# A change to a kernel

A Trainium2 kernel in raw Bass. Each change is traced through the code before it is run; then its result is given, and at the end why.

## The inputs

From the reference program:

~~~python
D_MODEL = 1024
BATCH = 1
SEQ = 256
DEPTH = 2
DEC_BATCH = 1
DEC_SEQ = 32
PAST_LEN = 512
CHUNK = 64
HEAD_DIM = 64
A_HEADS = 4
IDX_HEADS = 8
IDX_DIM = 32
TOPK_MAX = 256
B_GROUPS = 4
B_CHUNK = 128
C_HEADS = 4
D_HEADS = 4
BRANCH_WIDTH = 4 * HEAD_DIM
N_BRANCH = 4
D_FF = 2816
CONV_W = 3
Q_BLOCK = 128
ROPE_THETA = 10000.0
EPS = 1e-6
F_BIAS_INIT = 2.0
IN_SIZES = (A_HEADS * HEAD_DIM, A_HEADS * HEAD_DIM, A_HEADS * HEAD_DIM,
            IDX_HEADS * IDX_DIM, IDX_DIM, IDX_HEADS,
            B_GROUPS * HEAD_DIM, B_GROUPS * HEAD_DIM,
            C_HEADS * HEAD_DIM, C_HEADS * HEAD_DIM, C_HEADS * HEAD_DIM, C_HEADS,
            D_HEADS * HEAD_DIM, D_HEADS * HEAD_DIM, D_HEADS * HEAD_DIM)
IN_COLS = sum(IN_SIZES)
kernel_name = 'hybrid_streaming_encoder_step'
~~~

The reference program's inputs, by name, type and shape:

~~~text
x_prompt: float32 [1, 256, 1024]
x_sample: float32 [1, 32, 1024]
cache_a_k: float32 [2, 1, 512, 4, 64]
cache_a_v: float32 [2, 1, 512, 4, 64]
cache_a_kidx: float32 [2, 1, 512, 32]
cache_c_k: float32 [2, 1, 512, 4, 64]
cache_c_v: float32 [2, 1, 512, 4, 64]
cache_c_logf: float32 [2, 1, 512, 4]
cache_d_k: float32 [2, 1, 512, 4, 64]
cache_d_v: float32 [2, 1, 512, 4, 64]
state_ffn_conv: float32 [2, 1, 2, 5632]
c_prompt: float32 [1, 1024]
c_sample: float32 [1, 1024]
norm1_g: float32 [2, 1024]
norm2_g: float32 [2, 1024]
w_mod: float32 [2, 1024, 6144]
b_mod: float32 [2, 6144]
w_in: float32 [2, 1024, 3116]
f_bias: float32 [2, 4]
lnv_g: float32 [2, 256]
lnv_b: float32 [2, 256]
w_spatial: float32 [2, 4, 128, 128]
b_spatial: float32 [2, 4, 128]
w_branch: float32 [2, 4, 256, 1024]
w_gate: float32 [2, 1024, 4096]
b_gate: float32 [2, 4096]
w_out: float32 [2, 1024, 1024]
w_up: float32 [2, 1024, 5632]
w_conv: float32 [2, 3, 5632]
b_conv: float32 [2, 5632]
w_down: float32 [2, 2816, 1024]
final_g: float32 [1024]
~~~

## The kernel

This version passes the check below. Parts that the changes do not touch are left out, as marked.

~~~python
from contextlib import ExitStack
import concourse.bass as bass
from concourse import mybir
F32 = mybir.dt.float32
F32R = mybir.dt.float32r
ALU = mybir.AluOpType
ACT = mybir.ActivationFunctionType
X = mybir.AxisListType.X
P = 128
DM = 1024
DEPTH = 2
TP, TS = 256, 32
T = TP + TS
PAST = 512
# ... lines 15 to 19 left out
KT = DM // P
# ... lines 21 to 25 left out
INADMISSIBLE = -1e38
TAKEN = -3e38
AQI, AKI, MISC, BU, BV, DQ, DK, DV, AQ, AK, AV, CQ, CK, CV = 0, 2, 3, 4, 6, 8, 10, 12, 14, 16, 18, 20, 22, 24
# ... lines 29 to 36 stand in the diff
F_AT, W_AT = 64, 96
PIECE = 1024
NMOD = 48
MOD_A = 16
# ... lines 41 to 46 stand in the diff
DOWN_SPLIT = (8, 7, 7)
BR_BANKS = (2, 3, 4, 6, 7)
IN_CHUNKS = ((0, 1), (1, 3), (3, 5), (5, 7), (7, 8), (8, 8))
# ... lines 50 to 53 left out
TILES = [("in", t) for t in range(NIN) if t != AKI]
# ... lines 55 to 72 left out
def slot_of(tile):
    return tile[1] if tile[0] == "in" else NIN + KT * tile[1] + tile[2]
# ... lines 75 to 102 left out
NSPLIT = Q_DOWN + KT * 3
NPIECE = NMOD + NSPLIT
NSTEP = NSPLIT - 1
RING = 4
# ... lines 107 to 130 left out
CC = T + 2
GAP = 2 + TP
UPB, SILB, PRODB = 0, 4, 6
def encoder(nc, x_fm, mod_first, mod_vecs, c_fm, stream, vecs, consts, final_g, keys_t, vals, kidx_t, logf_past, w_sp_t,
            y_fm, o_proj, o_ki, o_vb, o_logf, o_conv):
    with ExitStack() as ctx:
        top = [0]
        def place(name, shape, dt, at=None):
            size = 4
            for n in shape[1:]:
                size *= n
            size = (size + 31) // 32 * 32
            off = top[0] if at is None else at
            if at is None:
                top[0] = off + size
                assert top[0] <= 224 * 1024 - 64, (name, top[0])
            return nc.alloc_sbuf_tensor_at(name, shape, dt, offset=off), off, size
        base = (nc.sbuf_base + 31) // 32 * 32
        top[0] = base
        raw, _, _ = place("raw", [P, RING, PIECE], F32)
        whi, _, _ = place("whi", [P, RING, PIECE], F32R)
        wlo, _, _ = place("wlo", [P, RING, PIECE], F32R)
        cst, _, _ = place("cst", [P, NCONST], F32)
        vec, _, _ = place("vec", [P, NVEC], F32)
        x, _, _ = place("x", [P, KT, T], F32)
        work, work_at, _ = place("work", [P, KT, T], F32)
        hh, _, _ = place("hh", [P, KT, CC], F32R)
        hl, _, _ = place("hl", [P, KT, CC], F32R)
        oh, _, _ = place("oh", [P, KT, CC], F32R)
        ol, _, _ = place("ol", [P, KT, CC], F32R)
        proj, proj_at, proj_n = place("proj", [P, NIN, T], F32)
        gates, gates_at, gates_n = place("gates", [P, 4 * KT, T], F32)
        kvk, kv_at, _ = place("kvk", [P, 2, PAST], F32)
        kvv, _, _ = place("kvv", [P, 4, 2 * P], F32)
        mraw, _, _ = place("mraw", [P, 2, PIECE], F32)
        kix, kix_at, _ = place("kix", [P, PAST], F32)
        wsp, wsp_at, _ = place("wsp", [P, 4, P], F32)
        mod_rows, _, _ = place("mod_rows", [P, 4 * P], F32, at=wsp_at)
        first, _, n = place("first", [P, MOD_A, PIECE], F32, at=proj_at)
# ... lines 170 to 176 stand in the diff
        at = [gates_at]
        def scratch(name, shape):
            t, off, n = place(name, shape, F32, at=at[0])
            at[0] += n
            assert at[0] <= gates_at + gates_n, name
# ... lines 182 to 186 left out
        sums_m, _, n = place("merged", [P, KT, T], F32, at=merged_at)
        assert n <= at[0] - merged_at
# ... lines 189 to 193 left out
        fr8 = scratch("fr8", [P, TP + PAST + TS])
        gb_at = at[0]
# ... lines 196 to 201 stand in the diff
        cpad, _, _ = place("cpad", [P, 32 * (KT + 1)], F32)
        sel, _, _ = place("sel", [P, 32], F32)
        quarters, _, _ = place("quarters", [P, 4], F32)
        w_rows, _, _ = place("w_rows", [P, 2, TS], F32)
        positive, _, n = place("positive", [P, 2, PAST + TS], F32, at=work_at)
        assert n <= KT * T * 4
        mod, _, _ = place("mod", [P, NMOD, 2], F32)
        mvec, _, _ = place("mvec", [P, DEPTH * NMV], F32)
        norm_a, _, _ = place("norm_a", [P, 2, KT, 2], F32)
        d_new, _, _ = place("d_new", [TS, 2, P], F32, at=kix_at)
        tail, _, _ = place("tail", [P, 2 * FT, 2, 2], F32)
# ... lines 213 to 218 stand in the diff
        def sem(name):
            return ctx.enter_context(nc.semaphore(name))
        per_layer = {}
        def signal(name, n):
            per_layer[name] = n
            return sem(name)
        raw_loaded = [sem(f"raw_loaded{s}") for s in range(RING)]
        bank_free = [sem(f"bank_free{b}") for b in range(2)]
        TILES2 = (DOWN_TILE + KT) // 2
        start_loaded = sem("start_loaded")
        consts_loaded = sem("consts_loaded")
        y_stored = sem("y_stored")
# ... lines 231 to 237 left out
        first_loaded = [sem(f"first_loaded{i}") for i in range(MOD_A_PAIRS)]
        scale_known = sem("scale_known")
        first_gap = sem("first_gap")
        c_loaded, x_loaded = sem("c_loaded"), sem("x_loaded")
        mod_loaded = signal("mod_loaded", 2 * 16 * MOD_PAIRS)
        mod_read = signal("mod_read", MOD_PAIRS)
        hi_ready = signal("hi_ready", NSTEP)
        lo_ready = signal("lo_ready", NSTEP)
        piece_done = signal("piece_done", NSTEP + 24)
# ... lines 247 to 263 left out
        roped = signal("roped", 7)
# ... lines 265 to 325 left out
        silued = signal("silued", FT)
        product_ready = signal("product_ready", FT)
        fah_ready = signal("fah_ready", FT)
# ... lines 329 to 334 stand in the diff
        start_at["squares_added"] = KT
        start_at.update(mod_read=MOD_A_PAIRS, rows_taken=2, rows_turned=2, mod_ready=2, uh_ready=KT, ul_ready=KT)
        settled = sem("settled")
        def upto(l, signal, k=None):
            n = per_layer[signal.name]
            return l * n + ((n if k is None else k) + start_at.get(signal.name, 0))
        def taken(l, tiles):
            return l * TILES2 + (tiles + 1)
        def slot_for(l, piece):
            return (l * NSTEP + piece) % RING
        def loaded(l, piece, more=0):
# ... lines 346 to 352 stand in the diff
                return q + 1
            if q >= S_OUT:
                return q + 1 + 24
            return last_tile(q) + 1
        def split_at(n):
            return [q for q in range(AHEAD, S_OUT + AHEAD) if max(done(q - RING), 0) == n]
# ... lines 359 to 367 left out
        def _(sp):
            rounds = stream.rearrange("l (r s) p n -> l r s p n", s=2)
            sp.dma_start(cmod[:, :, 0:2], c_fm).then_inc(c_loaded, 16)
            def load_first(a, b):
                for i in range(a, b):
                    sp.dma_start(first[:, i, :], mod_first[i]).then_inc(first_loaded[i // 2], 16)
            sp.dma_start(x[:], x_fm).then_inc(x_loaded, 16)
            sp.dma_start(cst[:, 0:EARLY_CONST], consts[:, 0:EARLY_CONST]).then_inc(start_loaded, 16)
            sp.dma_start(mvec[:], mod_vecs[:, 0:DEPTH * NMV]).then_inc(start_loaded, 16)
            load_first(MOD_A // 2, MOD_A)
            load_first(0, MOD_A // 2)
            for l in range(DEPTH):
                def load_piece(q):
                    slot = slot_for(l, q)
                    if l or q >= RING:
                        sp.wait_ge(lo_ready, upto(l, lo_ready, q - RING + 1))
                    for tile, a, e, c in parts_of(q):
                        o = raw[:, slot, c * P:(c + e - a) * P]
                        if tile[0] == "half":
                            halves = lambda ap: ap.rearrange("p (k h n) -> p k h n", k=KT, h=2)
                            sp.dma_start(halves(raw[:, slot, :])[:, :, c, :],
                                         halves(stream[l, tile[1]])[:, :, 0, :]).then_inc(raw_loaded[slot], 16)
                        elif tile[0] == "branch":
                            w = stream[l, NMOD + NIN + 4 * KT + 2 * BRANCHES[tile[1]] + tile[2] // 4]
                            n = tile[2] % 4 * P
                            sp.dma_start(o.rearrange("p (k n) -> p k n", n=P),
                                         w.rearrange("p (k n) -> p k n", k=2)[:, a:e, n:n + P]).then_inc(raw_loaded[slot], 16)
                        else:
                            w = stream[l, tile[1] if tile[0] == "piece" else NMOD + NIN + KT * BRANCHES[tile[1]] + tile[2]]
                            sp.dma_start(o, w[:, a * P:e * P]).then_inc(raw_loaded[slot], 16)
# ... lines 398 to 402 left out
                sp.wait_ge(bank_free[0], taken(l, 0))
                sp.wait_ge(bank_free[1], taken(l, 0))
                sp.wait_ge(mod_ready, upto(l, mod_ready, 0))
# ... lines 406 to 413 stand in the diff
                                slot = slot_for(l, q + j)
# ... lines 415 to 420 stand in the diff
                first_store = piece_at(33) + 6
                for q in range(RING, S_OUT):
# ... lines 423 to 441 left out
                    if q == first_store:
                        sp.wait_ge(roped, upto(l, roped))
# ... lines 444 to 449 left out
                        sp.dma_start(o_vb[l, 1], proj[:, BV + 1, TP:T]).then_inc(proj_stored, 16)
                        sp.dma_start(o_logf[l], lf[0:NH, :]).then_inc(proj_stored, 16)
# ... lines 452 to 458 stand in the diff
                sp.wait_ge(y_ready, k // 2 + 1)
                sp.dma_start(y_fm[:, k:k + 2, :], work[:, k:k + 2, :]).then_inc(y_stored, 16)
            sp.wait_ge(y_stored, 16 * KT // 2)
            sp.wait_ge(proj_stored, DEPTH * 16 * N_PROJ_STORES)
            sp.wait_ge(tail_stored, DEPTH * 16 + 1)
        @block.gpsimd
        def _(pool):
            for s in (*bank_free, lo_ready, piece_done, tail_stored):
                pool.sem_inc(s, 1)
            for l in range(DEPTH):
                def low(slot, q):
                    pool.wait_ge(hi_ready, upto(l, hi_ready, q + 1))
                    nc.gpsimd.tensor_tensor(wlo[:, slot, :], raw[:, slot, :], whi[:, slot, :].bitcast(F32),
                                                  ALU.subtract).then_inc(lo_ready, 1)
                def lows(a, b):
                    n = (b - a) // RING
                    if n:
                        with pool.Fori(0, n) as r:
                            for j in range(RING):
                                low(slot_for(l, a + j), r * RING + (a + j))
                    for q in range(a + n * RING, b):
                        low(slot_for(l, q), q)
                def norm_low(n, a=0, b=KT):
                    high, dst, src, w = (hh, hl, work, T) if n == 1 else (oh, ol, hup, CC)
# ... lines 483 to 486 left out
                def lows_and_norm(q, n, steps):
                    for pieces, a, b in steps:
                        lows(q, q + pieces)
                        q += pieces
# ... lines 491 to 501 left out
                lows(q, NSTEP + (AHEAD if l + 1 < DEPTH else 0))
        @block.tensor
        def _(pe):
            mm = nc.tensor.matmul
            ident = cst[:, C_ID:C_ID + P]
# ... lines 507 to 517 stand in the diff
                pe.wait_ge(rows_taken, taken_rows)
                for m in range(4):
                    i = mm(ps[:, bank, m * 32:m * 32 + 2 * blocks], mod_rows[:, m * P:(m + 1) * P],
                           sel[:, 0:2 * blocks], start=True, stop=True, skip_group_check=True)
# ... lines 522 to 529 left out
            half = MOD_A_PAIRS // 2
            for bank, pairs in enumerate((range(half, MOD_A_PAIRS), range(half))):
                for i, n in enumerate(pairs):
                    if (bank, i) == (0, 2):
# ... lines 534 to 536 left out
                    mod_quad(bank, i // 2, i % 2, [first[:, 2 * n + c, :] for c in range(2)])
                    if bank or i >= 2:
                        keep_awake(1 if i == 3 else 2)
                mod_turn(bank, half // 2, bank + 1)
                keep_awake(1 if bank else 2)
            for l in range(DEPTH):
                def mod_pair(n):
                    pe.wait_ge(mod_loaded, upto(l, mod_loaded, 32 * (n + 1)))
                    m = n - MOD_B_PAIRS
# ... lines 546 to 552 stand in the diff
                        if ready is not None:
                            pe.wait_ge(ready, upto(l, ready, before + i + 1))
                        a, b = k * P * wcols[0] + wcols[1] * P, k * P * wcols[0] + wcols[1] * P + P
                        mm(out, whi[:, slot, a:b], high, start=(i == 0 and wcols[2]), stop=False)
                        mm(out, whi[:, slot, a:b], low, start=False, stop=False)
                        last = mm(out, wlo[:, slot, a:b], high, start=False, stop=(i == n - 1 and wcols[3]))
                    return last
                def highs_then_lows(out, slot, terms, q, first=True, final=True, ready=None):
                    for i, (k, high, low) in enumerate(terms):
                        if ready is not None:
                            pe.wait_ge(ready, upto(l, ready, i + 1))
                        mm(out, whi[:, slot, i * P:(i + 1) * P], high, start=(i == 0 and first), stop=False)
                        mm(out, whi[:, slot, i * P:(i + 1) * P], low, start=False, stop=False)
                    pe.wait_ge(lo_ready, upto(l, lo_ready, q + 1))
                    for i, (k, high, low) in enumerate(terms):
                        last = mm(out, wlo[:, slot, i * P:(i + 1) * P], high, start=False, stop=(i == len(terms) - 1 and final))
                    return last
# ... lines 570 to 578 left out
                def highs_first(out, q, terms):
                    slot = slot_for(l, q)
# ... lines 581 to 583 left out
                    pe.wait_ge(lo_ready, upto(l, lo_ready, q + 1))
                    for i, (k, high, low) in enumerate(terms):
                        last = mm(out, wlo[:, slot, k * P:(k + 1) * P], high, start=False, stop=(i == KT - 1))
                    return last
                def mixer_tile(n, out, terms, ready=None):
                    for i, (high, low) in enumerate(terms):
                        q, c = divmod(CHUNK0[n] + i, KT)
                        if i == 0 or c == 0:
                            pe.wait_ge(lo_ready, upto(l, lo_ready, q + 1))
                        if ready is not None:
                            pe.wait_ge(ready, upto(l, ready, i + 1))
                        slot, w = slot_for(l, q), slice(c * P, (c + 1) * P)
                        mm(out, whi[:, slot, w], high, start=(i == 0), stop=False)
                        mm(out, whi[:, slot, w], low, start=False, stop=False)
                        last = mm(out, wlo[:, slot, w], high, start=False, stop=(i == len(terms) - 1))
                    last.then_inc(piece_done, 1)
                pe.wait_ge(mod_ready, upto(l, mod_ready, 0))
                pe.sem_inc(settled, 1)
                def swap(n):
                    t = ROPED[n]
                    if l + n == 0:
# ... lines 605 to 610 stand in the diff
                        pe.wait_ge(roped, upto(l, roped, n))
                    perm = C_PI if n < ROPED_EARLY else C_PA
                    if t == AKI:
                        mm(ps[0:IDX, SWAP_BANK[n], 0:T], cst[0:IDX, perm:perm + IDX], proj[0:IDX, MISC, :], start=True,
                           stop=True).then_inc(swapped, 1)
                        return
                    mm(ps[:, SWAP_BANK[n], 0:T], cst[:, perm:perm + P], proj[:, t, :], start=True, stop=True).then_inc(swapped, 1)
                def index_dots(n):
                    c, h = n // IH, n % IH
                    j, r = h // 4, 32 * (h % 4)
                    if n == 0:
                        pe.wait_ge(ki_spread, upto(l, ki_spread))
                        pe.wait_ge(roped, upto(l, roped, ROPED_EARLY))
# ... lines 624 to 627 left out
                def sample_dots(j):
# ... lines 629 to 633 left out
                    for r in range(0, P, TS):
                        mm(ps[r:r + TS, 2, :], proj[r:r + TS, AQI + j, TP:T], kix[r:r + TS, :], start=True, stop=True,
                           skip_group_check=True)
# ... lines 637 to 794 left out
                def attend(n, k, q_t, k_t, v_t):
                    if k == 0:
                        pe.wait_ge(probs_tok, upto(l, probs_tok, 4 * n))
                        pe.wait_ge(roped, upto(l, roped))
# ... lines 799 to 836 left out
                for q, tile in enumerate(TILES):
# ... lines 838 to 842 left out
                    if q < NI:
                        if l or q >= AHEAD:
                            pe.wait_ge(lo_ready, upto(l, lo_ready, q + 1))
# ... lines 846 to 867 left out
                    if t == 6:
                        pe.wait_ge(roped, upto(l, roped, 1))
# ... lines 870 to 896 left out
                    if t == 19:
                        pe.wait_ge(scored, upto(l, scored))
                        pe.wait_ge(bank_free[0], taken(l, NIN // 2 - 5))
                        pe.wait_ge(bank_free[1], taken(l, NIN // 2 - 5))
# ... lines 901 to 906 left out
                    if t == 21:
                        pe.wait_ge(ol_ready, upto(l, ol_ready, 2))
                        pe.wait_ge(v_tok, upto(l, v_tok, 1))
                        for h in range(NH):
                            j, r = h // 2, 64 * (h % 2)
                            i = mm(ps[0:TS, 6 + h % 2, j * TS:(j + 1) * TS], proj[r:r + 64, DK + j, TP:T],
                                   proj[r:r + 64, DQ + j, TP:T], start=(j == 0), stop=True, skip_group_check=True)
                        i.then_inc(znew_ready, 1)
                    if t == 23:
                        pe.wait_ge(znew_keep, upto(l, znew_keep))
                        for b in range(2):
                            i = mm(ps[0:TS, 6 + b, 0:2 * TS], cst[0:TS, C_NTRI:C_NTRI + TS], d_new[:, 0, b * 64:(b + 1) * 64],
                                   start=False, stop=True, skip_group_check=True)
# ... lines 920 to 933 left out
                        attend(0, t - 32, CQ, CK, CV)
                    if 42 <= t < 52:
# ... lines 936 to 941 stand in the diff
                    if t == mod_step(MOD_PAIRS - 1) + 1 and l + 1 < DEPTH:
                        mod_turn(MOD_BANK, MOD_A_PAIRS // 2, upto(l, rows_taken, 2))
                for m in range(KT):
                    t = OUT_TILE + m
                    pe.wait_ge(lo_ready, upto(l, lo_ready, S_OUT + m + 1))
                    pe.wait_ge(bank_free[t % 2], taken(l, t // 2))
                    product(ps[:, t % 2, 0:T], slot_for(l, S_OUT + m), (1, 0, True, True), merged_terms,
                            merged_l if m == 0 else None).then_inc(piece_done, 1)
                def up_piece(slot, q, bank, convolved_tiles):
                    pe.wait_ge(hi_ready, upto(l, hi_ready, q + 1))
                    pe.wait_ge(convolved, upto(l, convolved, convolved_tiles))
                    highs_then_lows(ps[:, bank, 2:2 + CC], slot, up_terms, q).then_inc(piece_done, 1)
                for j in range(NU):
                    pe.wait_ge(lo_ready, upto(l, lo_ready, S_UP + j + 1))
                    o = ps[:, up_bank(j), 2:2 + CC]
                    if j == 0:
                        pe.wait_ge(pads_ready, upto(l, pads_ready, 1))
                        i = first_tile(o, slot_for(l, S_UP), 2)
                    else:
                        i = product(o, slot_for(l, S_UP + j), (1, 0, True, True), u_terms[2])
                    i.then_inc(piece_done, 1)
                pe.wait_ge(pads_ready, upto(l, pads_ready, 2))
                def passes(j, chunks, weights=whi, rows=oh, ready=None, last=False):
                    slot = slot_for(l, S_UP + 4 + j)
                    for k in range(*chunks):
                        if ready is not None:
                            pe.wait_ge(ready, upto(l, ready, KT + k + 1))
                        i = mm(ps[:, UPB + j, 2:2 + CC], weights[:, slot, k * P:(k + 1) * P], rows[:, k, :],
# ... lines 970 to 981 left out
                pe.wait_ge(lo_ready, upto(l, lo_ready, S_UP + 5))
                passes(0, (0, KT), weights=wlo)
                passes(0, (early, KT), rows=ol, ready=hl_ready, last=True)
                passes(1, (early, KT), rows=ol)
                pe.wait_ge(lo_ready, upto(l, lo_ready, S_UP + 6))
                passes(1, (0, KT), weights=wlo, last=True)
                for j in range(2, 4):
# ... lines 989 to 993 left out
                    pe.wait_ge(lo_ready, upto(l, lo_ready, S_UP + 4 + j + 1))
                    passes(j, (0, KT), weights=wlo, last=True)
                with pe.Fori(0, 2 * FT // 4 - 2) as r:
                    for j in range(4):
                        up_piece(slot_for(l, S_UP + j), r * 4 + (S_UP + 8 + j), UPB + j, r * 4 + (j + 5))
                pe.wait_ge(convolved, upto(l, convolved, 2 * FT - 2))
                pe.sem_inc(settled, 1)
                for m in range(KT):
# ... lines 1002 to 1007 stand in the diff
                        if m == 0:
                            pe.wait_ge(fal_ready, upto(l, fal_ready, k0 + DOWN_SPLIT[c]))
                        terms = [(k, fah[:, k0 + k, :], fal[:, k0 + k, :]) for k in range(DOWN_SPLIT[c])]
                        highs_then_lows(ps[:, t % 2, 0:CC], slot_for(l, S_DOWN + n), terms, S_DOWN + n, c == 0, c == 2).then_inc(piece_done, 1)
                        k0 += DOWN_SPLIT[c]
            pe.wait_ge(squares_added, upto(DEPTH, squares_added, -1))
            mm(ps[:, 7, 0:T], cst[:, C_ONE:C_ONE + P], work[:, 0, :], start=True, stop=False)
            pe.wait_ge(squared, upto(DEPTH, squared, 0))
            mm(ps[:, 7, 0:T], cst[:, C_ONE:C_ONE + P], work[:, KT - 1, :], start=False, stop=True).then_inc(sums_ready, 1)
        @block.scalar
        def _(act):
# ... lines 1019 to 1039 left out
            for l in range(DEPTH):
# ... lines 1041 to 1044 left out
                def high(q):
                    slot = slot_for(l, q)
                    act.wait_ge(raw_loaded[slot], loaded(l, q))
# ... lines 1048 to 1051 left out
                    A(whi[:, slot, :], raw[:, slot, :], ACT.Copy).then_inc(hi_ready, 1)
                def high_in_loop(r, q, k, step):
                    slot = slot_for(l, q)
                    act.wait_ge(raw_loaded[slot], loaded(l, q, r * (16 * step // RING)))
                    act.wait_ge(piece_done, upto(l, piece_done, r * step + k))
                    A(whi[:, slot, :], raw[:, slot, :], ACT.Copy).then_inc(hi_ready, 1)
# ... lines 1058 to 1103 left out
                def take_proj(q, t, bank):
                    act.wait_ge(piece_done, upto(l, piece_done, q + 1))
                    A(proj[:, t, :], ps[:, bank, 0:T], ACT.Copy, scale=cst[:, C_QS + t:C_QS + t + 1]).then_inc(bank_free[bank], 1)
# ... lines 1107 to 1170 left out
                def attend(n, k, q_t):
                    if k == 1:
# ... lines 1173 to 1178 left out
                        if n:
                            act.wait_ge(roped, upto(l, roped))
# ... lines 1181 to 1305 left out
                def up_tile(p, odd, g, r):
# ... lines 1307 to 1314 left out
                    bank = up_bank(u) if r is None and p == 0 else UPB + u
# ... lines 1316 to 1322 left out
                def silu(p, odd):
# ... lines 1324 to 1326 left out
                    A(ps[:, SILB + odd, 0:CC], conv[:, 2 * odd, :], ACT.Silu).then_inc(silued, 1)
                def product_high(p, odd):
                    act.wait_ge(product_ready, upto(l, product_ready, p + 1))
                    A(fah[:, bass.ds(p, 1), :] if not isinstance(p, int) else fah[:, p:p + 1, :],
                            ps[:, PRODB + odd:PRODB + odd + 1, 0:CC], ACT.Copy).then_inc(fah_ready, 1)
# ... lines 1332 to 1346 left out
                with act.Fori(0, FT // 2 - 1) as r:
# ... lines 1348 to 1352 left out
                act.wait_ge(fal_ready, upto(l, fal_ready))
                if l + 1 < DEPTH:
                    u_shift(1)
                def square_down(m):
                    square(m, DOWN_TILE + m)
                    if l + 1 < DEPTH:
# ... lines 1359 to 1361 left out
                for m in range(KT):
                    split_pieces(S_DOWN + 3 * m + (m == 0), S_DOWN + 3 * m + 2)
                    if m:
                        square_down(m - 1)
                    split_pieces(S_DOWN + 3 * m + 2, S_DOWN + 3 * m + 3)
                square_down(KT - 1)
            act.wait_ge(sums_ready, upto(DEPTH, sums_ready, 1))
            A(rstd[:], ps[:, 7, 0:T], ACT.Ln, scale=1.0 / DM, bias=eps).then_inc(fin[2], 1)
            act.wait_ge(fin[2], 1)
            A(rstd[:], rstd[:], ACT.Exp, scale=-0.5).then_inc(fin[3], 1)
# ... lines 1372 to 1377 stand in the diff
            V.tensor_scalar(cs, cs, 1.0, None, ALU.add).then_inc(c_ready, 1)
            dve.wait_ge(c_ready, 2)
            V.reciprocal(cs, cs).then_inc(c_ready, 1)
            dve.wait_ge(c_ready, 3)
            V.tensor_tensor(cpad[:].rearrange("p (k n) -> p k n", n=32)[:, 0:KT, 30:32], cs, cmod[:, :, 0:2], ALU.mult).then_inc(c_sig, 1)
            def newton(link, n):
                y, v = rstd[:], ps[:, 7, 0:T]
                link(V.scalar_tensor_tensor(v, v, n * EPS, y, ALU.add, ALU.mult))
                link(V.scalar_tensor_tensor(v, v, -0.5 / n, y, ALU.mult, ALU.mult))
                link(V.scalar_tensor_tensor(y, v, 1.5, y, ALU.add, ALU.mult))
            def add_square(l, n, k):
# ... lines 1389 to 1394 left out
                last = KT - 1 if l < DEPTH else KT - 2
                V.tensor_tensor(work[:, 0, :] if k == last else ps[:, 7, 0:T], ps[:, 7, 0:T], work[:, k, :],
                                ALU.add).then_inc(squares_added, 1)
            def mod_take(bank, pairs_read):
                dve.wait_ge(mod_read, pairs_read)
                V.tensor_copy(mod_rows[:], ps[:, bank, :]).then_inc(rows_taken, 1)
            def mod_add(bank, turned_rows, m0, blocks, at):
# ... lines 1402 to 1413 left out
            V.tensor_tensor(sel[:], quarter(0), quarter(1), ALU.add).then_inc(c_ready, 1)
            for g in (2, 3):
                dve.wait_ge(c_ready, g + 2)
                V.tensor_tensor(sel[:], sel[:], quarter(g), ALU.add).then_inc(c_ready, 1)
            V.tensor_reduce(quarters[:], cst[:, C_ID:C_ID + P].rearrange("p (g n) -> p g n", g=4), X, ALU.add).then_inc(c_ready, 1)
# ... lines 1419 to 1442 left out
            for l in range(DEPTH):
# ... lines 1444 to 1453 left out
                def normed(n, a, b):
                    half = [ps[:, bank, 2:2 + T] for bank in (6, 2 if n == 1 else 1)]
                    at = (n - 1) * KT
                    for k in range(a, b + 1):
                        if k < b:
                            if k > 1:
                                dve.wait_ge(h_scaled, upto(l, h_scaled, at + k - 1))
                            V.tensor_tensor(half[k % 2], x[:, k, :], ps[:, 7, 0:T], ALU.mult).then_inc(x_scaled, 1)
# ... lines 1462 to 1464 left out
                def normed_in_turn(a, b):
                    half = ps[:, 6, 2:2 + T]
                    for k in range(a, b):
                        dve.wait_ge(h_scaled, upto(l, h_scaled, KT + k))
                        V.tensor_tensor(half, x[:, k, :], ps[:, 7, 0:T], ALU.mult).then_inc(x_scaled, 1)
                        dve.wait_ge(x_scaled, upto(l, x_scaled, KT + k + 1))
                        affine(2, k, half)
                def scale_tile(t, bank, at, scale):
# ... lines 1473 to 1484 left out
                    i.then_inc(in_scaled if t < S_OUT else up_scaled, 1)
# ... lines 1486 to 1508 left out
                def rotate(n):
# ... lines 1510 to 1512 left out
                    if t == AKI:
# ... lines 1514 to 1516 left out
                        V.tensor_tensor(proj[k, AKI, :], ps[k, b, 0:T], scr[k, n % 2, :], ALU.add).then_inc(roped, 1)
# ... lines 1518 to 1520 left out
                    V.tensor_tensor(proj[:, t, :], ps[:, b, 0:T], scr[:, n % 2, :], ALU.add).then_inc(roped, 1)
# ... lines 1522 to 1539 left out
                def add_score(n):
# ... lines 1541 to 1548 left out
                    else:
                        dve.wait_ge(scored, upto(l, scored, n))
                        V.scalar_tensor_tensor(s, d, w, s, ALU.mult, ALU.add).then_inc(scored, 1)
# ... lines 1552 to 1567 left out
                def mask_z(h):
                    z = ps[:, 2 + h % 2, :].rearrange("p (a n) -> p a n", n=P)[:, 0:3:2, :]
                    dve.wait_ge(z_ready, upto(l, z_ready, h + 1))
                    V.tensor_tensor(z, z, strict.unsqueeze(1).broadcast_to([P, 2, P]), ALU.add).then_inc(z_masked, 1)
                def keep(h):
                    b = h % 2
                    dve.wait_ge(z_log, upto(l, z_log, h + 1))
                    V.scalar_tensor_tensor(d_keep[:, b, :], ps[:, 2 + b, :], 0.0, d_keep[:, b, :], ALU.max, ALU.add).then_inc(keep_ready, 1)
# ... lines 1576 to 1648 left out
                def add_up(b, m):
# ... lines 1650 to 1656 left out
                    if b == NB - 1:
                        V.tensor_tensor(y, y, sums_m[:, m, :], ALU.add).then_inc(merged, 1)
                    elif late(TILES[n]) >= 0:
                        V.tensor_tensor(sums_m[:, m, :], y, sums_m[:, m, :], ALU.add).then_inc(late_added, 1)
                    else:
                        V.tensor_tensor(sums_m[:, m, :], y, sums_m[:, m, :], ALU.add).then_inc(bank_free[TURN0[n] % 2], 1)
# ... lines 1663 to 1674 left out
                for tile in TILES:
# ... lines 1676 to 1768 left out
                    if t == 22:
                        dve.wait_ge(znew_ready, upto(l, znew_ready))
                        z4 = znew.rearrange("p b (j n) -> p b j n", j=2)
                        V.tensor_tensor(z4, z4, strict[0:TS, 0:TS].unsqueeze(1).unsqueeze(1).broadcast_to([TS, 2, 2, TS]), ALU.add).then_inc(znew_masked, 1)
                        mask_z(1)
                        keep(0)
                    if t == 23:
                        dve.wait_ge(znew_log, upto(l, znew_log))
                        V.scalar_tensor_tensor(keep_new, znew, 0.0, keep_new, ALU.max, ALU.add).then_inc(znew_keep, 1)
# ... lines 1778 to 1801 left out
                    if 42 < t <= 52:
                        attend(1, t - 42)
                    if t == 54:
                        dve.wait_ge(mod_ready, upto(l, mod_ready, 1))
                        norm_scale(in_order, 1, 4 * KT, slice(l * NMV + M_G2, l * NMV + M_G2 + KT))
                    if t == mod_step(MOD_B_PAIRS - 1) + 1:
                        mod_take(MOD_BANK, upto(l, mod_read, MOD_B_PAIRS))
                    if t == mod_step(MOD_B_PAIRS - 1) + 2:
                        mod_add(MOD_BANK, upto(l, rows_turned, 1), MOD_A, MOD_B_PAIRS // 2, l * NMV + MOD_A)
                    if t in last_rounds:
                        choose(2, last_rounds[t], t == 47)
                    if l + 1 < DEPTH:
                        if t == mod_step(MOD_PAIRS - 1) + 1:
                            mod_take(MOD_BANK, upto(l, mod_read, MOD_PAIRS))
                        if t == mod_step(MOD_PAIRS - 1) + 2:
                            mod_add(MOD_BANK, upto(l, rows_turned, 2), 0, MOD_A_PAIRS // 2, (l + 1) * NMV)
                dve.wait_ge(merged_l, upto(l, merged_l))
                V.memset(hup[:, :, TP:TP + 2], 0.0)
                V.memset(ps[:, 2:6, 0:2], 0.0).then_inc(pads_ready, 1)
                for m in range(KT):
                    dve.wait_ge(piece_done, upto(l, piece_done, done(S_OUT + m)))
# ... lines 1823 to 1837 left out
                def convolve(p, odd, g):
# ... lines 1839 to 1850 left out
                    V.scalar_tensor_tensor(conv[:, u, :], up[:, 0:CC], w[0], conv[:, u, :], ALU.mult, ALU.add).then_inc(convolved, 1)
                def multiply(p, odd):
                    dve.wait_ge(silued, upto(l, silued, p + 1))
                    dve.wait_ge(convolved, upto(l, convolved, p * 2 + 2))
                    V.tensor_tensor(ps[:, PRODB + odd, 0:CC], ps[:, SILB + odd, 0:CC], conv[:, 2 * odd + 1, :], ALU.mult).then_inc(product_ready, 1)
                def product_low(p, odd):
                    dve.wait_ge(fah_ready, upto(l, fah_ready, p + 1))
                    o = (bass.ds(p, 1) if not isinstance(p, int) else slice(p, p + 1))
                    V.tensor_tensor(fal[:, o, :], ps[:, PRODB + odd:PRODB + odd + 1, 0:CC], fah[:, o, :].bitcast(F32), ALU.subtract).then_inc(fal_ready, 1)
# ... lines 1860 to 1862 left out
                def pair(p, odd, first=False):
                    convolve(p, odd, 0)
                    if not first:
                        multiply(p - 1, 1 - odd)
                    convolve(p, odd, 1)
                    if not first:
# ... lines 1869 to 1873 left out
                with dve.Fori(0, FT // 2 - 1) as r:
# ... lines 1875 to 1878 left out
                    assert count[0] - before == CONV_LINKS, count[0] - before
                count[0] += CONV_LINKS * (FT // 2 - 2)
                conv_at[0] = 0
                multiply(FT - 1, 1)
                product_low(FT - 1, 1)
# ... lines 1884 to 1894 stand in the diff
            count = [0]
            def link(ins):
                count[0] += 1
# ... lines 1898 to 1904 left out
_OUTS = [("y_fm", (P, KT, T)), ("o_proj", (DEPTH, 6, P, 2, T)), ("o_ki", (DEPTH, IDX, T)), ("o_vb", (DEPTH, 2, P, TS)),
         ("o_logf", (DEPTH, NH, T)), ("o_conv", (DEPTH, P, 2 * FT, 4))]
def _constants(np):
# ... lines 1908 to 1910 left out
    for at, width in ((C_PA, HD), (C_PI, IDX)):
        half = width // 2
        partner = j // width * width + (j % width + half) % width
# ... lines 1914 to 1924 left out
    for width, cos_at, sin_at in ((HD, C_COSA, C_SINA), (IDX, C_COSI, C_SINI)):
        half = width // 2
# ... lines 1927 to 1959 left out
    at = np.concatenate([[0], np.cumsum(widths)])
# ... lines 1961 to 2024 left out
~~~

## The check

Each version is built for the chip and then run in the instruction-level simulator with its race detector on. The run must end, and the outputs must be finite and agree with the reference within bounds. A version can fail by a data race, a semaphore race, a deadlock, NaN or inf, wrong values, a read of memory that it has not written, or a refusal by the build. The simulator fills memory that was never written with NaN and refuses most reads of bytes that still belong to an earlier tile.

## Change 1, to the kernel above

~~~diff
--- before.py
+++ after.py
@@ -29,8 +29,8 @@
 NIN = 26
 ROPED = (AKI, AQI, AQI + 1, AQ, AQ + 1, AK, AK + 1)
 ROPED_EARLY = 3
-SWAP_AT = {4: (0, 1, 2), 22: (3,), 24: (4,), 26: (5,), 28: (6,)}
-SWAP_BANK = (4, 3, 5, 4, 4, 4, 4)
+SWAP_AT = {4: (0, 1), 6: (2,), 22: (3,), 24: (4,), 26: (5,), 28: (6,)}
+SWAP_BANK = (4, 3, 3, 4, 4, 4, 4)
 DOT_BANKS = (2, 3, 4, 6)
 MOD_BANK = 5
 FROW, WROW = 0, 32
@@ -41,6 +41,8 @@
 MOD_A_PAIRS, MOD_PAIRS = MOD_A // 2, NMOD // 2
 MOD_B_PAIRS = MOD_PAIRS - MOD_A_PAIRS
 MOD_BLOCKS = NMOD // 4
+SIDE_BLOCKS = 4
+SIDE_LOADS = {8: (1,), 10: (2,), 12: (3,), 16: (4,), 18: (5,), 20: (6,), 22: (7,)}
 Q_IN, Q_GATE, Q_BRANCH, Q_OUT, Q_UP = 0, 26, 58, 66, 74
 Q_DOWN = Q_UP + 2 * FT
 S_OUT, S_UP, S_DOWN = Q_OUT - 1, Q_UP - 1, Q_DOWN - 1
@@ -170,7 +172,7 @@
         assert n <= gates_at + gates_n - proj_at
         fah, _, n = place("fah", [P, FT, CC], F32R, at=proj_at)
         fal, _, n2 = place("fal", [P, FT, CC], F32R, at=proj_at + n)
-        hup, _, n3 = place("hup", [P, KT, CC], F32, at=proj_at + n + n2)
+        hup, hup_at, n3 = place("hup", [P, KT, CC], F32, at=proj_at + n + n2)
         assert n + n2 + n3 <= gates_at + gates_n - proj_at and n + n2 >= proj_n
         probs, _, n = place("probs", [P, 1024], F32, at=work_at)
         probs_t, _, n2 = place("probs_t", [P, 8, P], F32, at=work_at + n)
@@ -196,6 +198,9 @@
         gb = scratch("gb", [P, GB, T])
         lfp, _, _ = place("lfp", [8, PAST], F32, at=gb_at + 7 * T * 4)
         conv, _, _ = place("conv", [P, 4, CC], F32, at=kv_at)
+        side_sums, _, n = place("side_sums", [P, 2, 2, 512], F32, at=hup_at)
+        assert n <= n3
+        side_w, _, _ = place("side_w", [P, 2, PIECE], F32, at=kv_at)
         lf, _, _ = place("lf", [8, T], F32)
         small, _, _ = place("small", [P, 64], F32)
         cmod, _, _ = place("cmod", [P, KT, 4], F32)
@@ -213,6 +218,7 @@
         fg, _, _ = place("fg", [P, KT], F32)
         rstd, _, _ = place("rstd", [P, T], F32)
         shifts, _, _ = place("shifts", [P, NI, 2], F32)
+        one_pad, _, _ = place("one_pad", [P, 63], F32)
         ctx.enter_context(nc.sbuf_tensor("fence", [P, top[0] - base + 64], mybir.dt.uint8))
         ps = ctx.enter_context(nc.psum_tensor("ps", [P, 8, 512], F32))
         flat = ps[:].rearrange("p b n -> p (b n)")
@@ -329,6 +335,8 @@
         fal_ready = signal("fal_ready", FT)
         c_ready, c_exp, c_sig = sem("c_ready"), sem("c_exp"), sem("c_sig")
         y_ready = sem("y_ready")
+        side_loaded = [sem(f"side_loaded{s}") for s in range(2)]
+        side_turn, side_added = sem("side_turn"), sem("side_added")
         fin = [sem(f"final{i}") for i in range(6)]
         start_at = {"lo_ready": 1, "piece_done": 1, "tail_stored": 1}
         start_at["squared"] = KT
@@ -346,7 +354,11 @@
             at = l * NSTEP + piece
             return more + 16 * sum(len(parts_of(n % NSTEP)) for n in range(at % RING, at + 1, RING))
         def mod_pairs(l):
-            return MOD_PAIRS if l + 1 < DEPTH else MOD_B_PAIRS
+            return MOD_PAIRS if l + 1 < DEPTH else own_pairs(l)
+        def own_pairs(l):
+            return MOD_B_PAIRS - (2 * SIDE_BLOCKS if l else 0)
+        def side_pair(i):
+            return side_w if i % 2 else mraw
         act_own, dve_own = sem("act_own"), sem("dve_own")
         def done(q):
             if q < 0:
@@ -406,8 +418,23 @@
                 sp.dma_start(vec[:], vecs[l]).then_inc(vecs_loaded, 16)
                 sp.dma_start(wsp[:], w_sp_t[l]).then_inc(vecs_loaded, 16)
                 sp.dma_start(lfp[:], logf_past[l]).then_inc(vecs_loaded, 16)
-                def out_rounds():
-                    with sp.Fori(0, (NSTEP - S_OUT) // 4) as r:
+                def load_side(i):
+                    if i >= 2:
+                        sp.wait_ge(side_turn, 4 * (i - 1))
+                    n = MOD_B_PAIRS - 2 * SIDE_BLOCKS + i
+                    sp.dma_start(side_pair(i)[:], rounds[1, NIN // 2 + n].rearrange("s p n -> p s n")).then_inc(side_loaded[i % 2], 16)
+                def down_pairs():
+                    for q in range(S_DOWN, NSTEP, 2):
+                        sp.wait_ge(lo_ready, upto(l, lo_ready, q - 2))
+                        for j in range(2):
+                            slot = slot_for(l, q + j)
+                            sp.dma_start(raw[:, slot, :], rounds[l, (NMOD + q + 1) // 2, j]).then_inc(raw_loaded[slot], 16)
+                        if q - S_DOWN == 8:
+                            sp.wait_ge(fal_ready, upto(l, fal_ready))
+                        for i in SIDE_LOADS.get(q - S_DOWN, ()):
+                            load_side(i)
+                def out_rounds(last):
+                    with sp.Fori(0, (last - S_OUT) // 4) as r:
                         for q in (S_OUT, S_OUT + 2):
                             sp.wait_ge(lo_ready, upto(l, lo_ready, r * 4 + (q - 2)))
                             for j in range(2):
@@ -415,6 +442,8 @@
                                 sp.dma_start(raw[:, slot, :], rounds[l, r * 2 + (NMOD + q + 1) // 2, j]).then_inc(raw_loaded[slot], 16)
                 def load_mod(n):
                     sp.wait_ge(mod_read, upto(l, mod_read, n))
+                    if l and n == 0:
+                        sp.wait_ge(side_turn, 8 * SIDE_BLOCKS)
                     sp.dma_start(mraw[:], rounds[l, NIN // 2 + n].rearrange("s p n -> p s n")).then_inc(mod_loaded, 32)
                 after = {piece_at(mod_step(n)) + 6: n + 1 for n in range(mod_pairs(l) - 1)}
                 stores = dict(enumerate((AK, AV, CK, CV, DK, DV)))
@@ -452,7 +481,13 @@
                     if 0 <= q - first_store < 6:
                         t = stores[q - first_store]
                         sp.dma_start(o_proj[l, q - first_store], proj[:, t:t + 2, :]).then_inc(proj_stored, 16)
-                out_rounds()
+                if l:
+                    out_rounds(NSTEP)
+                else:
+                    sp.wait_ge(mod_read, upto(l, mod_read))
+                    load_side(0)
+                    out_rounds(S_DOWN)
+                    down_pairs()
                 sp.wait_ge(tap_ready, upto(l, tap_ready))
                 sp.dma_start(o_conv[l], tail[:].rearrange("p t s c -> p t (s c)")).then_inc(tail_stored, 16)
             for k in range(0, KT, 2):
@@ -507,11 +542,11 @@
             def turn(out, in_):
                 k = in_.shape[0]
                 return mm(out, in_, ident[0:k, 0:k], start=True, stop=True, is_transpose=True)
-            def mod_quad(bank, j, half, pieces):
+            def mod_quad(bank, j, half, pieces, first=True):
                 for g in range(4):
                     at = 32 * (4 * half + g)
                     i = mm(ps[32 * g:32 * g + 32, bank, :], cpad[:, at + 30 - 2 * j:at + 62 - 2 * j],
-                           pieces[g // 2][:, (g % 2) * 512:(g % 2 + 1) * 512], start=(j + half == 0), stop=True,
+                           pieces[g // 2][:, (g % 2) * 512:(g % 2 + 1) * 512], start=(first and j + half == 0), stop=True,
                            skip_group_check=True)
                 i.then_inc(mod_read, 1)
             def mod_turn(bank, blocks, taken_rows):
@@ -546,7 +581,14 @@
                     if m == 0:
                         pe.wait_ge(mod_ready, upto(l, mod_ready, 1))
                     k = n if m < 0 else m
-                    mod_quad(MOD_BANK, k // 2, k % 2, [mraw[:, i, :] for i in range(2)])
+                    mod_quad(MOD_BANK, k // 2, k % 2, [mraw[:, i, :] for i in range(2)], l == 0)
+                def add_side_blocks(b):
+                    pe.wait_ge(side_turn, 8 * (b + 2))
+                    for g in range(4):
+                        row = 2 * (MOD_B_PAIRS // 2 - SIDE_BLOCKS + b + g // 2) + g % 2
+                        i = mm(ps[32 * g:32 * g + 32, MOD_BANK, :], one_pad[:, 31 - row:63 - row], side_sums[:, g // 2, g % 2, :],
+                               start=(b == 0), stop=True, skip_group_check=True)
+                    i.then_inc(side_added, 1)
                 def product(out, slot, wcols, terms, ready=None, before=0):
                     n = len(terms)
                     for i, (k, high, low) in enumerate(terms):
@@ -605,6 +647,8 @@
                         pe.wait_ge(consts_loaded, 16 * 2)
                     i = in_no(MISC if t == AKI else t)
                     pe.wait_ge(bank_free[i % 2], taken(l, i // 2 + 1))
+                    if n == 2:
+                        pe.wait_ge(roped, upto(l, roped, 2))
                     if n == 3:
                         pe.wait_ge(v_tok, upto(l, v_tok, 1))
                     elif n > 3:
@@ -936,6 +980,8 @@
                         attend(1, t - 42, AQ, AK, AV)
                     for n in range(mod_pairs(l)):
                         if mod_step(n) == t:
+                            if l and n == 0:
+                                add_side_blocks(2)
                             mod_pair(n)
                     if t == mod_step(MOD_B_PAIRS - 1) + 1:
                         mod_turn(MOD_BANK, MOD_B_PAIRS // 2, upto(l, rows_taken, 1))
@@ -1002,6 +1048,8 @@
                     k0 = 0
                     t = DOWN_TILE + m
                     pe.wait_ge(bank_free[t % 2], taken(l, t // 2))
+                    if l == 0 and m == 4:
+                        add_side_blocks(0)
                     for c in range(3):
                         n = 3 * m + c
                         pe.wait_ge(hi_ready, upto(l, hi_ready, S_DOWN + n + 1))
@@ -1372,6 +1420,9 @@
         @block.vector
         def _(dve):
             V = nc.vector
+            V.memset(one_pad[:, 0:31], 0.0)
+            V.memset(one_pad[:, 32:63], 0.0)
+            V.memset(one_pad[:, 31:32], 1.0)
             V.memset(cpad[:], 0.0).then_inc(c_ready, 1)
             dve.wait_ge(c_exp, 1)
             cs = cmod[:, :, 2:4]
@@ -1884,11 +1935,33 @@
                 if l + 1 < DEPTH:
                     dve.wait_ge(mod_ready, upto(l, mod_ready, 2))
                     norm_scale(in_order, 0, KT, slice((l + 1) * NMV + M_G1, (l + 1) * NMV + M_G1 + KT))
+                def add_side_pair(i):
+                    dve.wait_ge(side_loaded[i % 2], 16 * (i // 2 + 1))
+                    if i == 4:
+                        dve.wait_ge(side_added, 1)
+                    for c in range(4):
+                        k = 4 * (i % 2) + c
+                        w = side_pair(i)[:, c // 2, c % 2 * 512:(c % 2 + 1) * 512]
+                        if k:
+                            dve.wait_ge(side_turn, 8 * (i // 2) + k)
+                        for g in range(2):
+                            total = ps[:, 2 + g, :]
+                            by = cpad[:, 32 * k + 30 + g:32 * k + 31 + g]
+                            if k == 0:
+                                s = V.tensor_scalar(total, w, by, None, ALU.mult)
+                            else:
+                                s = V.scalar_tensor_tensor(side_sums[:, i // 2 % 2, g, :] if k == KT - 1 else total, w, by, total,
+                                                           ALU.mult, ALU.add)
+                        s.then_inc(side_turn, 1)
+                if l + 1 < DEPTH:
+                    add_side_pair(0)
                 for m in range(KT):
                     dve.wait_ge(piece_done, upto(l, piece_done, done(S_DOWN + 3 * m + 2)))
                     add_back(m, DOWN_TILE + m, 40, (0, TP + 2))
                     if l + 1 < DEPTH:
                         u_low(1, m, DOWN_TILE + m)
+                        if m + 1 < 2 * SIDE_BLOCKS:
+                            add_side_pair(m + 1)
                     elif m < KT - 1:
                         add_square(l + 1, 1, m)
             dve.wait_ge(fin[3], 1)
~~~

### Trace

1. Hunks in order.
   - SWAP_AT/SWAP_BANK: swap 2 moves from step 4 to step 6 and from bank 5 to bank 3.
   - Constants SIDE_BLOCKS=4 and SIDE_LOADS.
   - `hup_at` is kept; `side_sums` goes over `hup`, `side_w` over `kvk`/`kvv`; `one_pad` is new (252 bytes).
   - Semaphores `side_loaded`, `side_turn`, `side_added`.
   - `mod_pairs`/`own_pairs` give layer 1 fewer pairs; `side_pair` chooses `side_w` or `mraw`.
   - SP: `load_side`, `down_pairs`, `out_rounds(last)`, and an extra wait in `load_mod`.
   - PE: `mod_quad` gets `first`; `add_side_blocks` is new and is called at layer 0 `m == 4` and before layer 1 pair 0; swap 2 gets a wait on `roped`.
   - DVE: memsets of `one_pad`; `add_side_pair` in the down loop of layer 0.

2. Swap 2. With both swaps 1 and 2 in bank 3, can swap 2 overwrite values that DVE still reads? The new line `pe.wait_ge(roped, upto(l, roped, 2))` needs two rotations finished, and rotation 1 ends with the add that reads its bank and increments `roped`. That add is the last reader in the printed part of `rotate`, so the rewrite is ordered.

3. SP loop sizes. Q_UP=74 and FT=22 (D_FF/128), so Q_DOWN=118, S_DOWN=117, S_OUT=65, NSPLIT=118+24=142, NSTEP=141. `out_rounds(S_DOWN)` makes (117-65)/4=13 trips exactly, and `down_pairs` loads 24 pieces in 12 trips, q=117, 119, ..., 139. The first trip waits for q-2=115 under `lo_ready`, the same form as in the loop. Together 52+24=76 pieces, equal to the old 19·4. Nothing is lost here.

4. Side pairs in layer 0. SIDE_LOADS gives i=1 at offset 8, 2 at 10, 3 at 12, then 4..7 at 16..22; i=0 is loaded earlier. `load_side(i)` waits `side_turn >= 4*(i-1)`: i=2 needs pair 0 (4), i=3 needs pair 1 (8), i=7 needs pair 5 (24). DVE does pair 0 before m=0 and pair m+1 after m, so pair 5 follows m=4, whose last piece is offset 14; SP is then at offset 22. That chain can advance. Each pair adds 4, so `side_turn` ends at 32 = 8·SIDE_BLOCKS, the value that `load_mod` and `add_side_blocks(2)` (8·4) ask for.

5. Could PE and DVE block each other around `side_added`? PE at m=4 waits `side_turn >= 16`, that is pairs 0..3, which DVE finishes after m=2. DVE pair 4, after m=3, waits `side_added >= 1`, which PE raises before any m=4 product. PE's wait does not depend on pair 4. This closes.

6. Storage in layer 0. `side_w` shares its bytes with `conv`. The first load of it, i=1, comes after `sp.wait_ge(fal_ready, upto(l, fal_ready))`, and every `fal` increment follows the product that read `conv`. `load_side(0)` into `mraw` follows `sp.wait_ge(mod_read, upto(l, mod_read))` = 24+8 = 32, which all 8+24 quads meet. `side_sums` takes 2·2·512·4=8192 bytes within `hup`'s 8·290·4=9280.

7. Operands. `total` is fp32 PSUM, `w` and `by` are SBUF, and one PSUM tensor input per instruction agrees with what the Trainium skill states on the PSUM page. The k=7 output goes to SBUF. `one_pad[:, 31-row:63-row]` with row from 8 to 15 spans 32 columns inside 63, and its single one lands in output row `row`. The memsets write all 63 columns. Rows 8..15 are those that pairs 8..15 would fill, with j=4..7.

8. Accumulation in bank 5. `add_side_blocks(0)` starts each quadrant with `start=(b == 0)`, `add_side_blocks(2)` and layer 1's quads use start False. By the skill's PSUM rule the bits set by the first group make later ones add. The swap has left bank 5 for this purpose. Whether gate scratch overlays `side_sums` before layer 1's `add_side_blocks(2)` depends on left-out placements and on `mod_step`; this stays open.

9. Next, the counts of `mod_read`. Its only increment is `i.then_inc(mod_read, 1)` in `mod_quad`; `add_side_blocks` ends with `i.then_inc(side_added, 1)` and does not touch it. The prologue gives 8 (two banks, four pairs each). Layer 0 runs `range(mod_pairs(0))` = 24 pairs, total 32. Layer 1 runs `mod_pairs(1)` = own_pairs(1) = 16-8 = 8 pairs, total 40.

10. Who waits on it in layer 1? DVE still has `mod_take(MOD_BANK, upto(l, mod_read, MOD_B_PAIRS))` at `t == mod_step(MOD_B_PAIRS - 1) + 1`; no hunk alters that line. `upto(1, mod_read, 16)` = 1·24 + 16 + start_at 8 = 48. Previously layer 1 made 16 pairs, 8+24+16=48, exactly enough. Now only 40 is reached.

11. Can anything close the gap of 8? The DVE step sits in the loop over tiles with the condition on MOD_B_PAIRS alone, so it runs in layer 1 as it did before. Left-out lines are unchanged by the diff, so an unseen increment could not have grown to replace the eight missing quads; the 48 was exact only with them, and extra unseen ones would break the equality used by SP's `load_mod` wait. PE meanwhile reaches `mod_turn(MOD_BANK, MOD_B_PAIRS // 2, upto(l, rows_taken, 1))` and waits for `rows_taken`, raised only by the stalled `mod_take`. Both stand for ever.

12. Weighing. The layer 0 additions hold in the printed lines; the layer 1 overlay of `side_sums` is an open possibility. The unmet wait of 48 against 40 is certain on every schedule. The forecast is a hang in layer 1, with DVE at `mod_take` and PE behind it.

Verdict before the run: it deadlocks (chance of passing: 4 in 100).

### Result

The version deadlocked.

~~~text
DeadlockException: Deadlock detected!
simulate(): machine quiescent with 23 timeline(s) still parked — deadlock:
  The program has branches, so an instruction said to be still to come may never run.
  Core 0: DVE is stuck at I-11818 (TensorCopy, kernel.py:1451): mod_read (Sem129) is 40 and must be >= 48. Everything found on this core that adds to it has run; PE I-5331 (Matmult, kernel.py:548) is the last in program order.
  Core 0: ACT is stuck at I-9401 (EventSemaphore, just before kernel.py:1164): piece_done (Sem132) is 211 and must be >= 212. PE I-6023 (Matmult, kernel.py:640) would add 1, but comes 28 instructions after I-5993, where PE is stuck; 87 more instructions would add to it.
  Core 0: PE is stuck at I-5993 (Matmult, kernel.py:555): rows_taken (Sem133) is 4 and must be >= 5. DVE I-11818 (TensorCopy, kernel.py:1451) would add 1, but DVE is stuck at it.
  Core 0
~~~

## Trying a fix

Step 10 found it: `mod_take` is DVE's TensorCopy, stuck at `mod_read` 40 below 48, and PE's `rows_taken` 4 below 5 follows from it. The repair must ask layer 1 for `own_pairs(l)` quads while still turning all eight blocks, because the side sums fill the other rows.

~~~diff
--- before.py
+++ after.py
@@ -1857,5 +1857,5 @@
                         norm_scale(in_order, 1, 4 * KT, slice(l * NMV + M_G2, l * NMV + M_G2 + KT))
                     if t == mod_step(MOD_B_PAIRS - 1) + 1:
-                        mod_take(MOD_BANK, upto(l, mod_read, MOD_B_PAIRS))
+                        mod_take(MOD_BANK, upto(l, mod_read, own_pairs(l)))
                     if t == mod_step(MOD_B_PAIRS - 1) + 2:
                         mod_add(MOD_BANK, upto(l, rows_turned, 1), MOD_A, MOD_B_PAIRS // 2, l * NMV + MOD_A)
~~~

`own_pairs` is 16 in layer 0, so that wait is unchanged; in layer 1 it is 8, and 24 + 8 + 8 = 40 is reached by the last quad. That quad follows `add_side_blocks(2)` in PE's queue, so the copy sees the side rows too. `MOD_B_PAIRS // 2` stays right for the turn and the add. The remaining risk is a wrong side sum, or a race over `side_sums` in left-out code, which the hang could have hidden. Chance of passing: 88 in 100.

The patched version passed the check.

The run confirms that the 40 is reached and that no hang, race or wrong value was hidden behind it in the simulator; the patched version was not run on a chip. The patch cures the fault. It keeps the wait at all the quads that the layer runs, adds no order, and gives up neither an overlap nor a part of the change. The printed lines show no second place to mend.

## Why change 1 failed

The rule comes from the code and the message: a wait above the sum of all increments is never met. Before the change, the wait and PE's loop both used all `MOD_B_PAIRS` pairs in layer 1, so the target was met exactly. The Trainium skill's page on hangs names unsatisfiable semaphore waits as a cause, so a chip would hang too (not run).

The trace in hindsight. Steps 9 and 10 decided it, and they hold.

Step 11 is loose in "would break the equality used by SP's `load_mod` wait": the line is `sp.wait_ge(mod_read, upto(l, mod_read, n))`, a threshold, and extra increments would let it pass early, while PE may still read `mraw`. The message settles that point instead, since every increment found had run by then.

Step 8 left open whether gate scratch overlays `side_sums` too early. The patched version keeps that layout and passed the simulator's value check and race detector, so no overlay harmed that run.

To carry over. When a change makes one layer run fewer of a loop's increments, recompute from the new count the target of each wait on that semaphore, including waits on other engines that the diff leaves alone, such as `mod_take`.
